# A change to a kernel

A Trainium2 kernel in raw Bass. Each change is traced through the code before it is run; then its result is given, and at the end why.

## The inputs

From the reference program:

~~~python
D_MODEL = 2048
BATCH = 1
SEQ = 256
DEPTH = 1
NSA_HEADS = 16
NSA_KV_GROUPS = 4
NSA_HEAD_DIM = 128
CMP_BLOCK = 32
CMP_STRIDE = 16
SEL_BLOCK = 64
SEL_TOPK = 16
WINDOW = 512
Q_BLOCK = 128
ROPE_THETA = 10000.0
FORCED_SCORE = 1.0e4
SSM_EXPAND = 2
SSM_D_INNER = SSM_EXPAND * D_MODEL
SSM_HEAD_DIM = 64
SSM_HEADS = SSM_D_INNER // SSM_HEAD_DIM
SSM_GROUPS = 8
SSM_STATE = 128
CONV_WIDTH = 4
SSD_CHUNK = 128
XBC_W = SSM_D_INNER + 2 * SSM_GROUPS * SSM_STATE
D_FF = 4 * D_MODEL
EPS = 1e-6
NEG_INF = -1e30
TINY = 1e-30
Q_W = NSA_HEADS * NSA_HEAD_DIM
KV_W = NSA_KV_GROUPS * NSA_HEAD_DIM
NSA_GATE_W = 3 * NSA_HEADS
IN_SIZES = (Q_W, KV_W, KV_W, KV_W, KV_W, KV_W, KV_W, NSA_GATE_W,
            SSM_D_INNER, XBC_W, SSM_HEADS, 2 * D_MODEL)
IN_W = sum(IN_SIZES)
kernel_name = "nsa_mamba2_gated_hybrid_block"
~~~

The reference program's inputs, by name, type and shape:

~~~text
x: float32 [1, 256, 2048]
positions: int32 [1, 256]
norm_mix_w: float32 [1, 2048]
w_in: float32 [1, 2048, 19568]
cmp_pos_k: float32 [1, 32, 128]
cmp_pos_v: float32 [1, 32, 128]
cmp_k_w1: float32 [1, 4096, 128]
cmp_k_w2: float32 [1, 128, 128]
cmp_v_w1: float32 [1, 4096, 128]
cmp_v_w2: float32 [1, 128, 128]
conv_w: float32 [1, 4, 6144]
conv_b: float32 [1, 6144]
dt_bias: float32 [1, 64]
a_log: float32 [1, 64]
ssm_d: float32 [1, 64]
ssm_norm_w: float32 [1, 4096]
w_proj_nsa: float32 [1, 2048, 2048]
w_proj_ssm: float32 [1, 4096, 2048]
w_out: float32 [1, 2048, 2048]
norm_mlp_w: float32 [1, 2048]
w_up: float32 [1, 2048, 8192]
w_down: float32 [1, 8192, 2048]
norm_final_w: float32 [2048]
~~~

## The kernel

This version passes the check below. Parts that the changes do not touch are left out, as marked.

~~~python
from contextlib import ExitStack
import numpy as np
import concourse.bass as bass
from concourse import mybir
F32 = mybir.dt.float32
F32R = mybir.dt.float32r
BF16 = mybir.dt.bfloat16
I32 = mybir.dt.int32
ALU = mybir.AluOpType
ACT = mybir.ActivationFunctionType
AX = mybir.AxisListType
ds = bass.ds
P = 128
S = 256
D = 2048
# ... lines 16 to 30 left out
KT = 16
RING = 4
LEAD = 3
KC0, VC0, KS0, VS0, KW0, VW0 = (D + NC * i for i in range(6))
NG0 = D + 6 * NC
# ... lines 36 to 41 left out
C_KC, C_VC, C_KS, C_VS, C_KW, C_VW, C_AT = 0, 1, 2, 3, 4, 5, 6
C_PA = C_AT + 16
C_X0 = C_PA + 4
C_L1 = C_X0 + 2
C_PB1 = C_L1 + 8
C_L2 = C_PB1 + 4
C_PB2 = C_L2 + 6
C_WO = C_PB2 + 4
C_MLP = C_WO + 4
# ... lines 51 to 57 stand in the diff
E_L2 = E_L1 + 8
# ... lines 59 to 67 stand in the diff
SS_WO = 2 + 2 * SG + 8
def build(nc, a, out):
    ctx = ExitStack()
    with ctx:
        def sb(name, shape, dt=F32, c=ctx):
            return c.enter_context(nc.sbuf_tensor(name, shape, dt))
        def sem(name):
            return ctx.enter_context(nc.semaphore(name))
        acc = [[ctx.enter_context(nc.psum_tensor(f"acc{i}{t}", [P, NC], F32)) for t in range(2)] for i in range(2)]
# ... lines 77 to 84 left out
        LBh = sb("LBh", [P, KT, S], F32R)
        LBl = sb("LBl", [P, KT, S], F32R)
        GA = sb("GA", [P, 2, D])
        GB = sb("GB", [P, 2, D])
        BCT = sb("BCT", [P, KT, S])
        H = BCT[:, :, :].rearrange("p a b -> p (a b)").rearrange("p (t n) -> p t n", t=2)
        XR = sb("XR", [P, 2, NC])
        Y = sb("Y", [P, 2, NC])
        COLS = sb("COLS", [P, 368])
# ... lines 94 to 106 left out
        RS = sb("RS", [P, 4])
# ... lines 108 to 113 left out
        s_mm = sem("group_multiplied")
        s_acc = sem("chunk_evacuated")
        s_xa = sem("act_half_evacuated")
        s_tr = sem("bank_transposed")
        s_tra = sem("event_read_by_act")
        s_trd = sem("event_read_by_dve")
# ... lines 120 to 162 left out
        s_ps = sem("probability_blocks_spread")
        s_gt = sem("gate_tanh_ready")
        s_cw = sem("conv_weights_staged")
        s_ct = sem("conv_tanh_done")
        s_xs = sem("conv_output_ready")
# ... lines 168 to 198 left out
        s_fin = [[sem(f"output_ready{t}{n}") for n in range(2)] for t in range(2)]
        s_wf = sem("final_weights_landed")
        s_out = sem("output_stored")
        w_in = a["w_in"].rearrange("(k p) c -> p k c", p=P)
        def load_group(sp, C, j, w, k0, c0):
            sl = j % RING
            if not (isinstance(C, int) and 8 * C + j < RING):
                sp.wait_ge(s_lo, 8 * C + j - RING + 1)
            sp.dma_start(raw[:, sl, :, :], w[:, ds(k0 + 2 * j, 2), ds(c0, NC)]).then_inc(s_raw[sl], 16)
        def load_chunk(sp, C, w, k0, c0):
            for j in range(8):
                load_group(sp, C, j, w, k0, c0)
        def split_hi(act, C, j):
            sl = j % RING
            act.wait_ge(s_raw[sl], 16 * (2 * C + j // RING + 1))
            if not (isinstance(C, int) and 8 * C + j < RING):
                act.wait_ge(s_mm, 8 * C + j - RING + 1)
            act.activation(hi[:, sl, :, :], raw[:, sl, :, :], ACT.Copy).then_inc(s_hi, 1)
# ... lines 217 to 221 left out
        def slots(eng, split, C, n, hooks, last=False):
            for s in range(n):
# ... lines 224 to 226 left out
                for h in hooks.get(s, ()):
                    h()
        def mm_chunk(pe, C, par, Lh, Ll, hooks, s0=0, need=None, n=NC):
            if not (isinstance(C, int) and C < 2):
                pe.wait_ge(s_acc, C - 1)
            for j in range(8):
                for (se, v) in (need or {}).get(j, ()):
                    pe.wait_ge(se, v)
                mm_group(pe, 8 * C + j, par, j, Lh, Ll, n)
                for h in hooks.get(s0 + j, ()):
                    h()
        def mm_group(pe, g, par, j, Lh, Ll, n=NC):
# ... lines 239 to 249 left out
            x.then_inc(s_mm, 1)
# ... lines 251 to 260 left out
        def pe_event(pe, e, ready=()):
            if not (isinstance(e, int) and e == 0):
                pe.wait_ge(s_tra, 2 * e)
                pe.wait_ge(s_trd, e)
            for (se, v) in ready:
                pe.wait_ge(se, v)
        def pe_turn(pe, e, src, ready=(), banks=None, sm=None):
            if banks is None:
                pe_event(pe, e, ready)
            else:
                for (se, v) in ready:
                    pe.wait_ge(se, v)
            for b in range(2):
                for ct in (2 * b, 2 * b + 1):
                    for t in range(2):
                        x = pe.transpose((banks or TR)[b][:, (ct % 2) * S + t * P:(ct % 2) * S + (t + 1) * P],
                                         src[:, t, ct * P:(ct + 1) * P], identf[:, :])
                x.then_inc(sm or s_tr, 1)
        def act_split_t(act, e, Lh, k0, wc=None, banks=None, sm=None, done=None):
            for b in range(2):
                act.wait_ge(sm or s_tr, 2 * e + b + 1)
                for c in range(2):
# ... lines 283 to 287 left out
                    x = act.activation(o, src, ACT.Copy, scale=wc[:, ct:ct + 1] if wc is not None else 1.0)
                x.then_inc(done or s_tra, 1)
        def dve_split_t(dve, e, Lh, Ll, k0, wc=None, banks=None, sa=None, done=None):
# ... lines 291 to 304 left out
            x.then_inc(done or s_trd, 1)
# ... lines 306 to 310 left out
        def spread_blocks(eng, n, read):
            eng.wait_ge(s_tb, n + 1)
            eng.wait_ge(s_trd, read)
# ... lines 314 to 320 left out
        def act_split_s(act, n, Lh, k0, wc=None, later=0):
            act.wait_ge(s_sp[n % 2], 64 * (n // 2 + 1) + later)
            if wc is None:
                x = act.activation(tokens(Lh, k0), spread(n), ACT.Copy)
            else:
                for ct in range(4):
                    x = act.activation(tokens(Lh, k0 + ct, 1), spread(n, ct), ACT.Copy, scale=wc[:, ct:ct + 1])
            x.then_inc(s_tra, 2)
        def dve_split_s(dve, n, e, Lh, Ll, k0, wc=None):
# ... lines 330 to 337 left out
            x.then_inc(s_trd, 1)
        XCT = sb("XCT", [P, 8, S])
# ... lines 340 to 343 left out
        early = BCT[:, :, :].rearrange("p a s -> p (a s)")
# ... lines 345 to 365 left out
        def QT(r0, r1):
            t, b = r0 // 2, r0 % 2
            return GB[:, t, D - NC + b * S:D - NC + (b + r1 - r0) * S]
        def V_(t, b):
            return V3[:, 2 * t + b, :] if t + b < 2 else GA[:, 1, D - NC:D]
        VCB = GA[0:NCMP, 0, D - NC:D].rearrange("p (g d) -> p g d", g=NG)
# ... lines 372 to 394 left out
        PBT = [BCT[:, 8:12, :].rearrange("p k s -> p (k s)")] * 9 + [TH.rearrange("p a s -> p (a s)")] * 3 + [V3[:, 0:2, :].rearrange("p n c -> p (n c)")] * 4
        PTS = [BCT[:, 12:16, :].rearrange("p k s -> p (k s)")] * 3 + [flat_y]
# ... lines 397 to 419 left out
        MG = (Y, XR)
        PT = XC.rearrange("p a s -> p (a s)").rearrange("p (t n) -> p t n", t=2)
        ZR = XR
        block = ctx.enter_context(nc.Block())
        def last_hooks(hooks):
            last = {8: 6, 9: 7, 10: 8, 12: 9, 13: 9}
            return {last.get(s, s): h for s, h in hooks.items()}
        def heads4(x):
            return x.rearrange("p (h d) -> p h d", h=4)
        def heads8(x):
            return x.rearrange("p (h d) -> p h d", h=8)
        w1v = (GA, GB)
        UB = (TR, acc[1])
        SMG = GA[:, 0, 0:KT * 3 * NH].rearrange("p (k n) -> p k n", k=KT)
# ... lines 434 to 440 stand in the diff
        def _(sp):
            def load_x(n):
                sp.dma_start(GA[:, :, NC * n:NC * (n + 1)], x_rows[:, :, NC * n:NC * (n + 1)]).then_inc(s_x[n], 16)
            load_x(0)
            load_group(sp, C_KC, 0, w_in, 0, KC0)
            load_x(1)
            load_group(sp, C_KC, 1, w_in, 0, KC0)
            load_group(sp, C_KC, 2, w_in, 0, KC0)
            load_x(2)
            load_group(sp, C_KC, 3, w_in, 0, KC0)
            load_group(sp, C_KC, 4, w_in, 0, KC0)
            load_x(3)
            for j in (5, 6, 7):
                load_group(sp, C_KC, j, w_in, 0, KC0)
# ... lines 455 to 459 left out
            for C, c0 in ((C_VC, VC0), (C_KS, KS0), (C_VS, VS0), (C_KW, KW0), (C_VW, VW0)):
                load_chunk(sp, C, w_in, 0, c0)
            with sp.Fori(0, NG) as i:
                for k, c0 in enumerate((0, XBC0 + DI, GATE0, GATE0 + D)):
                    load_chunk(sp, C_AT + 4 * i + k, w_in, 0, c0 + NC * i)
            with sp.Fori(0, 2) as i:
                for k in range(2):
                    load_chunk(sp, C_PA + 2 * i + k, w_na, 0, 2 * NC * i + NC * k)
            load_chunk(sp, C_X0, w_in, 0, XBC0)
            load_chunk(sp, C_X0 + 1, w_in, 0, Z0)
            with sp.Fori(0, 4) as i:
                load_chunk(sp, C_L1 + 2 * i, w_in, 0, XBC0 + NC + NC * i)
                load_chunk(sp, C_L1 + 2 * i + 1, w_in, 0, Z0 + NC + NC * i)
            with sp.Fori(0, 2) as i:
                for k in range(2):
                    load_chunk(sp, C_PB1 + 2 * i + k, w_ss, 0, 2 * NC * i + NC * k)
            with sp.Fori(0, 3) as i:
                load_chunk(sp, C_L2 + 2 * i, w_in, 0, XBC0 + 5 * NC + NC * i)
                load_chunk(sp, C_L2 + 2 * i + 1, w_in, 0, Z0 + 5 * NC + NC * i)
            for s, (c, j) in enumerate(PAIR):
                sp.wait_ge(s_lo, 8 * C_PB2 + s - RING + 1)
                sp.dma_start(raw[:, s % RING, :, :],
                             w_ss[:, KT + 2 * j:KT + 2 * j + 2, NC * c:NC * (c + 1)]).then_inc(s_raw[s % RING], 16)
            for n in range(2, 4):
                load_chunk(sp, C_PB2 + n, w_ss, KT, NC * n)
            for n in range(4):
                load_chunk(sp, C_WO + n, w_ou, 0, NC * n)
            with sp.Fori(0, 4) as i:
                for k in range(4):
                    load_chunk(sp, C_MLP + 8 * i + k, w_up, 0, D * i + NC * k)
                for k in range(4):
# ... lines 491 to 497 stand in the diff
            def rms(n, width, o):
                pool.wait_ge(s_ss, n)
                pool.tensor_tensor(VV[:, 0:2], SS[:, 0:2], inv[:, 0:2] if width == D else inv[:, 2:4], ALU.mult)
                pool.drain()
                pool.tensor_scalar(VV[:, 0:2], VV[:, 0:2], EPS, None, ALU.add)
                pool.drain()
                pool.tensor_tensor(o, VV[:, 0:2], mhalf[:, 0:2], ALU.pow)
                pool.drain().then_inc(s_pow, 1)
# ... lines 506 to 512 left out
            pool.memset(inv[:, 0:2], 1.0 / D)
# ... lines 514 to 545 left out
            rms(2, D, RSX[:, 0:2])
            pool.tensor_scalar(RSX[:, 2:4], RSX[:, 0:2], 0.5, None, ALU.mult).then_inc(s_rx, 1)
            pool.wait_ge(s_trd, 4)
# ... lines 549 to 560 left out
            pool.dma_start(acs_rows.rearrange("(h l) -> h l", h=SH), ACST).then_inc(s_ato, 16)
            def stage_conv(m, tile):
                pool.wait_ge(s_cvp, m + 1)
                taps = COLS[:, CCW:CCW + 192].rearrange("p (i t) -> p i t", i=4)
                pool.tensor_copy(CWs[:, 0:4, :], taps[:, :, ds(tile, 4)]).then_inc(s_cw, 1)
                pool.tensor_copy(CWs[:, 4, :], COLS[:, ds(tile + CCB, 4)]).then_inc(s_cw, 1)
            pool.wait_ge(s_kcr, 2)
            pool.wait_ge(s_vcd, 1)
            pool.wait_ge(s_acc, C_AT)
# ... lines 570 to 582 stand in the diff
                    pool.wait_ge(s_trd, E_AT)
                for kt in range(2):
                    for b in range(2):
                        pool.tensor_copy(VSs[:, kt, b, :], V_(kt, b)[:, HD * i:HD * (i + 1)]).then_inc(s_stage, 1)
                pool.tensor_copy(VCs[0:NCMP, :], VCB[:, i, :]).then_inc(s_stage, 1)
                stage_conv(i, 32 + 4 * i)
                for r in range(4):
                    spread_probs(4 * i + r)
# ... lines 591 to 599 left out
            def skip_term(g, e):
                pool.wait_ge(s_trd, e + 1)
# ... lines 602 to 605 left out
            pool.wait_ge(s_trd, E_X0)
            pool.wait_ge(s_tra, 2 * E_X0)
            pool.wait_ge(s_ato, 16)
            def scan_iteration(t, m, e):
                stage_conv(m, 4 * t)
                load_rows(t)
                if not (isinstance(t, int) and t == 0):
                    rms(2 + 2 * t, NC, RS[:, 0:2])
                stage_scan(t)
                skip_term(t, e + 1)
            scan_iteration(0, 4, E_X0)
# ... lines 617 to 620 left out
            rms(18, NC, RS[:, 0:2])
# ... lines 622 to 630 left out
            pool.tensor_tensor(RS[:, 2:4], VV[:, 0:2], mhalf[:, 0:2], ALU.pow).then_inc(s_pow, 1)
            for n in range(16):
                spread_blocks(pool, 8 + n, E_MLP + n - 1)
            for t in range(2):
                pool.wait_ge(s_v, t + 2)
                pool.tensor_tensor(RS[:, t:t + 1], VV[:, t:t + 1], mhalf[:, 0:1], ALU.pow).then_inc(s_fr, 1)
        @block.tensor
        def _(pe):
# ... lines 639 to 641 left out
            def turn_x(n):
                free = [(s_tra, 2 * n - 2), (s_trd, n - 1)] if n > 1 else []
                pe_turn(pe, E_U + n, GA[:, :, NC * n:NC * (n + 1)], [(s_x[n], 16)] + free, banks=UB[n % 2], sm=s_tr)
            def small(q):
                pe.wait_ge(s_sml, 2)
                o = X7[0:SMALL, 0:S]
                for k in range(4 * q, 4 * q + 4):
                    wh, wl = LBh[:, k, 0:SMALL], LBl[:, k, 0:SMALL]
# ... lines 650 to 709 left out
            mm_chunk(pe, C_KC, 0, LAh, LAl, {0: [lambda: turn_x(2)], 3: [lambda: turn_x(3)]},
                     need={0: [(s_trd, 1)], 2: [(s_trd, 2)], 4: [(s_trd, 3)], 6: [(s_trd, 4)]})
            mm_chunk(pe, C_VC, 1, LAh, LAl, {0: [turn_columns], 2: [lambda: pe_turn(pe, E_KC, XR, [(s_acc, C_KC + 1)])],
                                             6: [lambda: compress(0)], 7: [lambda: compress_fold(0)]})
            mm_chunk(pe, C_KS, 0, LAh, LAl, {1: [compress_k2],
                                             2: [lambda: pe_turn(pe, E_VC, XR, [(s_acc, C_VC + 1)])],
                                             4: [compress_k3], 6: [lambda: compress(1)], 7: [lambda: compress_fold(1)]})
            mm_chunk(pe, C_VS, 1, LAh, LAl, {1: [compress_v2],
                                             2: [lambda: pe_turn(pe, E_KS, Y, [(s_rope, 1)])],
                                             3: [lambda: small(0)], 4: [lambda: small(1)], 5: [lambda: small(2)],
                                             6: [lambda: small(3)]})
            mm_chunk(pe, C_KW, 0, LAh, LAl, {0: [turn_small], 6: [cumsum]})
# ... lines 722 to 726 left out
            mm_chunk(pe, C_VW, 1, LAh, LAl, {0: [turn_cumsums], 2: [lambda: pe_turn(pe, E_KW, Y, [(s_rope, 2)])]})
            pe.wait_ge(s_atc, 1)
            def scores(i, r, e):
                n = 4 * i + r
                pe.wait_ge(s_tra, 2 * e + 2)
                pe.wait_ge(s_trd, e + 1)
# ... lines 733 to 747 left out
            def values(i, r, e):
                pe_event(pe, e)
                pe.wait_ge(s_stage, 5 * i + 5)
                pe.wait_ge(s_ps, 64 * (4 * i + r + 1))
                pt = PTS[i].rearrange("p (a b m j) -> p b m a j", a=4, b=2, m=4)
                for b in range(2):
                    pe.matmul(TR[0][:, 0:S], VSs[:, 0, b, :], pt[:, b, 0:2, :, :], start=(b == 0), stop=False,
                              skip_group_check=True)
                    x = pe.matmul(TR[0][:, P:S], VSs[:, 1, b, :], pt[:, b, 2, :, :], start=False, stop=False,
                                  skip_group_check=True)
                x.then_inc(s_tr, 1)
                pe.matmul(TR[0][:, 0:S].rearrange("p (t q) -> p t q", t=2), VCs[:, :], pt[:, :, 3, :, :], start=False, stop=True,
                          skip_group_check=True).then_inc(s_tr, 1)
            late = {}
            for i in range(0, NG):
# ... lines 763 to 780 stand in the diff
                pe.transpose(X7[:, 2 * P:3 * P], BTg[:, 0:P], identf[:, :])
                for c in range(2):
                    x = pe.matmul(X7[:, c * P:(c + 1) * P], BTg[:, c * P:(c + 1) * P], CTg[:, c * P:(c + 1) * P],
                                  start=True, stop=True)
                x.then_inc(s_cb, 1)
            def scan_state(g):
                pe.wait_ge(s_cbc, g + 1)
                pe.wait_ge(s_xd, g + 1)
# ... lines 789 to 798 left out
            def scan_y1(g):
                pe.wait_ge(s_y0d, g + 1)
                pe.wait_ge(s_w, 2 * g + 2)
                pe.matmul(X6[:, :], BCT[:, g + 8, P:S], ST[:, :], start=True, stop=True)
                scan_y(1).then_inc(s_ey, 1)
            def scan_turn_y(g):
                pe_turn(pe, None, Y, [(s_yn, g + 1)], banks=(X6, X7), sm=s_e3)
# ... lines 806 to 808 left out
            def turn_back(e, m):
                pe_event(pe, e, [(s_xs, m + 2)])
                for t in range(2):
                    for ct in range(4):
                        x = pe.transpose(TR[t][:, ct * P:(ct + 1) * P], XC[:, ct, t * P:(t + 1) * P], identf[:, :])
                    x.then_inc(s_tr, 1)
            def scan_iteration(C, par, e, m, g=None):
                hooks = scan_hooks(g) if g is not None else {}
                hooks[8] = hooks.get(8, []) + [lambda: pe_turn(pe, e, XR, [(s_acc, C + 1)])]
                hooks[15] = [lambda: turn_back(e + 1, m)]
                for k in range(2):
                    mm_chunk(pe, C + k, (par + k) % 2, LAh, LAl, {s - 8 * k: v for s, v in hooks.items() if s // 8 == k})
            scan_iteration(C_X0, C_X0 % 2, E_X0, 4)
            for i in range(0, 4):
                scan_iteration(C_L1 + 2 * i, C_L1 % 2, E_L1 + 2 * i, 5 + i, i)
            for i in range(0, 2):
                for k in range(2):
                    mm_chunk(pe, C_PB1 + 2 * i + k, (C_PB1 + k) % 2, LBh, LBl, {}, need={0: [(s_e3d, 5)]})
            for i in range(0, 3):
                scan_iteration(C_L2 + 2 * i, C_L2 % 2, E_L2 + 2 * i, 9 + i, i + 4)
            hooks = last_hooks(scan_hooks(7))
            pe.wait_ge(s_acc, C_PB2 - 1)
            for s, (c, j) in enumerate(PAIR):
                if s == 6:
                    pe.wait_ge(s_acc, C_PB2)
                if s == 12:
                    pe.wait_ge(s_e3d, 9)
                mm_group(pe, 8 * C_PB2 + s, (C_PB2 + c) % 2, j, LBh, LBl)
                for h in hooks.get(s, ()):
                    h()
            for n in range(2, 4):
                mm_chunk(pe, C_PB2 + n, (C_PB2 + n) % 2, LBh, LBl, {})
            for n in range(4):
# ... lines 842 to 855 stand in the diff
                    mm_chunk(pe, C + k, (C_MLP + k) % 2, LBh, LBl, {}, need={6: [(s_trd, E_MLP)]})
                for k in range(4):
                    if (i, k) == (3, 3):
                        mm_last(C + 7, (C_MLP + 3) % 2)
                    else:
                        mm_chunk(pe, C + 4 + k, (C_MLP + k) % 2, LAh, LAl, {}, need={6: [(s_trd, e + 4)]})
        @block.scalar
        def _(act):
            def take(C, par, o, n=NC, func=ACT.Copy, scale=RSX[:, 0:1]):
                act.wait_ge(s_mm, 8 * C + 8)
                act.activation(o, acc[par][0][:, 0:n], func, scale=scale).then_inc(s_xa, 1)
            def copy_t(e, o):
                act.wait_ge(s_tr, 2 * e + 1)
                act.activation(o, TR[0][:, :].rearrange("p (a s) -> p a s", a=2) if len(o.shape) == 3 else
                               TR[0][:, :].rearrange("p (a k n) -> p a k n", a=2, k=2), ACT.Copy).then_inc(s_tra, 2)
            act.dma_start(NAT[0:16, 4, :], a["norm_mix_w"].rearrange("(k p) -> k p", p=P)).then_inc(s_nw, 16)
            act.wait_ge(s_const, 1)
            act.activation(SS2[:, 0, 0:1], mhalf[:, 0:1], ACT.Copy)
# ... lines 874 to 888 left out
            def sines():
                act.wait_ge(s_ang, 1)
                for half, sc in ((0, -1.0), (1, 1.0)):
                    act.activation(TAB[:, 0, :, 64 * half:64 * half + 64], RR[:, 0, :, :], ACT.Sin, scale=sc).then_inc(s_sin, 1)
                    act.activation(TAB[:, 1, :, 64 * half:64 * half + 64], RR[:, 1, :, :], ACT.Sin).then_inc(s_sin, 1)
            def small_hi():
                act.wait_ge(s_smw, 32)
                act.activation(LBh[:, :, 0:3 * NH], SMG, ACT.Copy).then_inc(s_smh, 1)
                act.activation(LBh[:, :, 3 * NH:SMALL], SMD, ACT.Copy).then_inc(s_smh, 1)
            def copy_small():
                act.wait_ge(s_smm, 1)
                act.activation(SMT, X7[0:SMALL, 0:S], ACT.Copy).then_inc(s_smt, 1)
            def gates_dt():
                act.wait_ge(s_smt, 2)
                act.activation(SM[:, 0, :], X6[:, 0:SMALL], ACT.Copy, scale=RSX[:, 0:1])
                act.drain().then_inc(s_sma, 1)
                act.wait_ge(s_smd, 1)
                act.activation(SM[:, :, 0:3 * NH], SM[:, :, 0:3 * NH], ACT.Tanh, scale=0.5).then_inc(s_dta, 1)
                act.wait_ge(s_small, 16 * N_SMALL)
                act.activation(ROWS[:, 1, :], ROWS[:, 1, :], ACT.Exp).then_inc(s_dta, 1)
            def softplus():
                act.wait_ge(s_dts, 1)
                act.activation(TM[:, 2, :, :], TM[:, 1, :, :], ACT.Exp, scale=-1.0).then_inc(s_dta, 1)
                act.drain()
                act.activation(TM[:, 3, :, :], TM[:, 2, :, :], ACT.Ln, bias=1.0).then_inc(s_dta, 1)
            def copy_cumsums():
                act.wait_ge(s_att, 1)
                act.activation(ACST, X6[0:SH, S:2 * S], ACT.Copy).then_inc(s_atc, 1)
# ... lines 917 to 920 left out
            def first_half(n):
                act.wait_ge(s_cmp, n + 1)
                act.activation(CHF[0:NG * NCMP, :], X7[0:NG * NCMP, P:2 * P], ACT.Copy).then_inc(s_cpa, 1)
            def hidden(n, cnt):
                act.wait_ge(s_hid, cnt)
                act.activation(HT[:, :], X7[:, 0:NG * NCMP], ACT.Tanh, scale=0.5).then_inc(s_hta, 1)
            def take_kc():
                act.wait_ge(s_rx, 1)
                take(C_KC, 0, XR[:, 0, :])
            slots(act, split_hi, C_KC, 8, {2: [lambda: split_x(3)], 3: [lambda: squares_of_x(0)], 4: [lambda: squares_of_x(1)],
                                           7: [take_kc]})
            slots(act, split_hi, C_VC, 8, {2: [lambda: copy_t(E_KC, KV[:, 0:2, :])], 5: [sines], 6: [lambda: first_half(0)], 7: [lambda: take(C_VC, 1, XR[:, 0, :]), lambda: hidden(0, 1)]})
            slots(act, split_hi, C_KS, 8, {2: [lambda: copy_t(E_VC, KV[:, 0:2, :])], 6: [lambda: first_half(1)], 7: [lambda: take(C_KS, 0, XR[:, 0, :]), lambda: hidden(1, 4)]})
            slots(act, split_hi, C_VS, 8, {0: [small_hi], 2: [lambda: copy_t(E_KS, key_cols(0, 0))],
                                           7: [lambda: take(C_VS, 1, V_(0, 0)), copy_small]})
            slots(act, split_hi, C_KW, 8, {1: [gates_dt], 2: [softplus], 7: [lambda: take(C_KW, 0, XR[:, 0, :])]})
            slots(act, split_hi, C_VW, 8, {0: [decay_ends, copy_cumsums], 2: [lambda: copy_t(E_KW, key_cols(1, 0))],
                                           7: [lambda: take(C_VW, 1, V_(0, 1))]})
            def exps(n):
                act.wait_ge(s_nm, n + 1)
                if n:
                    act.wait_ge(s_pb, n)
                for k in range(4):
                    b = k % 2
                    o = probs(k)
                    src = X6[:, S * b:S * (b + 1)] if k < 2 else X7[:, P * b:P * (b + 1)]
                    act.activation(o, src, ACT.Exp, scale=SCALE, bias=NM[:, k:k + 1], accum_out=SUM[:, k:k + 1])
                act.activation(EC[:, :, :], SCB[:, :, :], ACT.Exp).then_inc(s_ex, 1)
            def scale_probs(n):
                act.wait_ge(s_rs, n + 1)
                for k in range(4):
                    x = act.activation(probs(k), probs(k), ACT.Copy, scale=SUM[:, k:k + 1])
                x.then_inc(s_p, 1)
            def head_out(h, e):
                act.wait_ge(s_tr, 2 * e + 2)
                act.activation(LBh[:, h, :], TR[0][:, 0:S], ACT.Copy).then_inc(s_tra, 2)
            def conv(e, m):
                act.wait_ge(s_cw, 2 * m + 2)
                act.wait_ge(s_xs, m + 1)
                for b in range(2):
                    act.wait_ge(s_tr, 2 * e + b + 1)
                    act.activation(TH[:, 2 * b:2 * b + 2, :], TR[b][:, :].rearrange("p (a s) -> p a s", a=2), ACT.Copy)
                    for c in range(2):
                        ct = 2 * b + c
                        x = act.activation(XC[:, ct, :], TR[b][:, c * S:(c + 1) * S], ACT.Identity,
                                           scale=CWs[:, 3, ct:ct + 1], bias=CWs[:, 4, ct:ct + 1])
                    x.then_inc(s_tra, 1)
                    act.drain().then_inc(s_cva, 1)
                act.drain().then_inc(s_trd, 1)
            def conv_tanh(m):
                act.wait_ge(s_cvp, m + 2)
                act.activation(TH[:, :, :], XC[:, :, :], ACT.Tanh).then_inc(s_ct, 1)
            def gate_first(C, par, G, c0):
                take(C, par, G[:, 0, ds(c0, NC)], func=ACT.Tanh, scale=RSX[:, 2:3])
            def gate_second(C, G, c0):
                act.wait_ge(s_acc, C + 1)
                act.activation(G[:, 1, ds(c0, NC)], G[:, 1, ds(c0, NC)], ACT.Tanh, scale=0.5).then_inc(s_gt, 1)
            act.drain().then_inc(s_ex, 1)
            act.wait_ge(s_ato, 16)
            late = {}
            for i in range(NG):
                C, e = C_AT + 4 * i, E_AT + PER_AT * i
                hk, late = late, {}
# ... lines 984 to 1000 stand in the diff
            for i in range(2):
                slots(act, split_hi, C_PA + 2 * i, 16, {} if i else late)
            def take_z(C, par, t):
                take(C, par, ZR[:, 0, :])
                act.wait_ge(s_acc, C + 1)
                act.activation(ZT[:, :, :], ZR[:, :, :], ACT.Tanh, scale=0.5).then_inc(s_zt, 1)
            def token_rows(e):
                for t in range(2):
                    act.wait_ge(s_tr, 2 * e + t + 1)
                    act.activation(XTOK[:, t, :], TR[t][:, :], ACT.Copy).then_inc(s_tra, 1)
# ... lines 1011 to 1013 left out
            def scan_state(g):
                act.wait_ge(s_st, g + 1)
                act.activation(ST[:, :], X7[:, :], ACT.Copy).then_inc(s_stc, 1)
# ... lines 1017 to 1020 left out
            def scan_norm(g):
                act.wait_ge(s_pow, g + 2)
                for t in range(2):
                    x = act.activation(Y[:, t, :], Y[:, t, :], ACT.Copy, scale=RS[:, t:t + 1])
                act.drain().then_inc(s_yn, 1)
            def scan_split(g, k0):
                act.wait_ge(s_pg, g + 1)
                act_split_t(act, g, LBh, k0, NWs, banks=(X6, X7), sm=s_e3, done=s_e3a)
# ... lines 1029 to 1031 left out
            def scan_iteration(C, par, e, m, g=None, k0=None):
                hk = scan_hooks(g, k0) if g is not None else {}
                hk[7] = [lambda: take(C, par, XR[:, 0, :])]
                hk[8] = [lambda: conv(e, m)]
                hk[12] = hk.get(12, []) + [lambda: conv_tanh(m)]
                hk[15] = [lambda: take_z(C + 1, (par + 1) % 2, m), lambda: token_rows(e + 1)]
                slots(act, split_hi, C, 16, hk)
            scan_iteration(C_X0, C_X0 % 2, E_X0, 4)
# ... lines 1040 to 1049 left out
            def residual_squares(C, n):
                act.wait_ge(s_acc, C + 1)
# ... lines 1052 to 1054 left out
            for n in range(4):
                w = COLS[:, CN2 + 4 * n - 4:CN2 + 4 * n]
                slots(act, split_hi, C_WO + n, 8,
                      {4 + (n > 0): [lambda: act_split_s(act, n + 3, LBh, 4 * n - 4, w) if n else act_split_s(act, 3, LAh, 12)], 7: [lambda: residual_squares(C_WO + n, n)]})
            def first_rows(C, par):
                act.wait_ge(s_pow, 10)
                take(C, par, XR[:, 0, :], func=ACT.Relu, scale=RS[:, 2:3])
            def mlp(i, last=False, first=False):
# ... lines 1063 to 1068 left out
                        hk[8 * k + 39] = [lambda k=k: residual_squares(C + 4 + k, k)]
                if first:
                    hk[4] = [lambda: act_split_s(act, 7, LBh, 12, COLS[:, CN2 + 12:CN2 + 16])]
                slots(act, split_hi, C, 64, hk, last)
            mlp(0, first=True)
            with act.Fori(1, 3) as i:
                mlp(i)
            mlp(3, last=True)
            for t in range(2):
# ... lines 1078 to 1089 stand in the diff
                dve.wait_ge(s_xa, xa)
                dve.tensor_scalar(o, acc[par][1][:, 0:n], RSX[:, 1:2], None, ALU.mult).then_inc(s_acc, 1)
            def copy_t(e, o):
                dve.wait_ge(s_tr, 2 * e + 2)
                dve.tensor_copy(o, TR[1][:, :].rearrange("p (a s) -> p a s", a=2) if len(o.shape) == 3 else
                                TR[1][:, :].rearrange("p (a k n) -> p a k n", a=2, k=2)).then_inc(s_trd, 1)
            def rope():
                def hv(x):
# ... lines 1098 to 1100 left out
                dve.tensor_tensor(hv(Y[:, :, :]), hv(XR[:, :, :]), cos, ALU.mult)
                for o, i_ in ((0, 64), (64, 0)):
                    sin = TAB[:, 0, 0:2, o:o + 64].unsqueeze(2).broadcast_to([P, 2, 4, 64])
                    dve.tensor_tensor(hv(T2)[:, :, :, o:o + 64], hv(XR[:, :, :])[:, :, :, i_:i_ + 64], sin, ALU.mult)
# ... lines 1105 to 1226 left out
            def take_rope(C, par, xa):
                take(C, par, XR[:, 1, :], xa)
                dve.drain()
                rope()
            def small_lo():
                for n, (c0, c1, src) in enumerate(((0, 3 * NH, SMG), (3 * NH, SMALL, SMD))):
                    dve.wait_ge(s_smh, n + 1)
                    dve.tensor_tensor(LBl[:, :, c0:c1], src, LBh[:, :, c0:c1].bitcast(F32), ALU.subtract).then_inc(s_sml, 1)
            def take_kc():
                dve.wait_ge(s_rx, 1)
                take(C_KC, 0, XR[:, 1, :], C_KC + 1)
            slots(dve, split_lo, C_KC, 8, {2: [lambda: split_x(3)], 7: [take_kc]})
            slots(dve, split_lo, C_VC, 8, {1: [columns], 2: [lambda: blocks(0, E_KC, CPK)], 3: [angles, lambda: reduce_angles(0)],
                                           4: [lambda: reduce_angles(1)], 6: [lambda: second_half(0)], 7: [lambda: take(C_VC, 1, XR[:, 1, :], C_VC + 1), lambda: hidden(0)]})
# ... lines 1241 to 1267 left out
                dve.drain()
                dve.reciprocal(SUM[:, :], SUM[:, :])
                dve.drain()
                dve.tensor_tensor(SUM[:, :], SUM[:, :], GR[:, n, :], ALU.mult)
                dve.drain()
                dve.tensor_tensor(PC[:, :, 0:NCMP], EC[:, :, :], SUM[:, 4:6].unsqueeze(2).broadcast_to([P, 2, NCMP]), ALU.mult)
                dve.drain().then_inc(s_rs, 1)
            def turn_probs(n):
# ... lines 1276 to 1281 stand in the diff
                    x = dve.transpose(PBT[n].rearrange("p (b h m j) -> p h m b j", b=4, h=2, m=4)[:, h, :, :, :],
                                      PB[:, 512 * h:512 * (h + 1)].rearrange("p (m i b) -> p m b i", m=4, b=4))
                x.then_inc(s_pb, 1)
            def head_out(h, e):
                dve.wait_ge(s_tra, 2 * e + 2)
                dve.tensor_tensor(LBl[:, h, :], TR[0][:, 0:S], LBh[:, h, :].bitcast(F32),
                                  ALU.subtract).then_inc(s_trd, 1)
            def taps(m, k):
                dve.wait_ge(s_cva, 2 * m + 2)
                for ct in range(4):
                    dve.scalar_tensor_tensor(XC[:, ct, k:S], TH[:, ct, 0:S - k], CWs[:, 3 - k, ct:ct + 1],
                                             XC[:, ct, k:S], ALU.mult, ALU.add)
                x = dve.drain()
                if k == 3:
                    x.then_inc(s_cvp, 1)
            def conv_out(m, o):
                dve.wait_ge(s_ct, m + 1)
                dve.scalar_tensor_tensor(o, TH[:, :, :], 1.0, XC[:, :, :], ALU.add, ALU.mult).then_inc(s_xs, 1)
            def gate_out(G, c0, n):
                dve.wait_ge(s_gt, n + 1)
                dve.tensor_scalar(G[:, :, ds(c0, NC)], G[:, :, ds(c0, NC)], 0.5, 0.5, ALU.mult, ALU.add)
            dve.drain().then_inc(s_xs, 1)
            dve.drain().then_inc(s_cvp, 1)
            dve.drain().then_inc(s_e3d, 1)
            late = {}
            for i in range(NG):
                C, e = C_AT + 4 * i, E_AT + PER_AT * i
                hk, late = late, {}
# ... lines 1310 to 1329 stand in the diff
            def mult_gate(C, par, cols):
                dve.wait_ge(s_mm, 8 * C + 8)
                for t in range(2):
                    x = dve.tensor_tensor(GA[:, t, cols], acc[par][t][:, :], GA[:, t, cols], ALU.mult)
                x.then_inc(s_acc, 1)
            for i in range(2):
                C = C_PA + 2 * i
                hk = {} if i else late
                hk[7] = hk.get(7, []) + [lambda: mult_gate(C, C_PA % 2, ds(2 * NC * i, NC))]
                hk[15] = [lambda: mult_gate(C + 1, (C_PA + 1) % 2, ds(2 * NC * i + NC, NC))]
# ... lines 1340 to 1352 left out
            def scan_split(g, k0):
                dve.wait_ge(s_pg, g + 1)
                dve_split_t(dve, g, LBh, LBl, k0, NWs, banks=(X6, X7), sa=s_e3a, done=s_e3d)
# ... lines 1356 to 1381 left out
            def scan_inputs(t, e):
# ... lines 1383 to 1386 left out
                x.then_inc(s_trd, 1)
# ... lines 1388 to 1390 left out
            def scan_iteration(C, par, e, m, xa, t, g=None, k0=None):
                hk = scan_hooks(g, k0) if g is not None else {}
                hk[7] = hk.get(7, []) + [lambda: take(C, par, XR[:, 1, :], xa + 1)]
                hk[9] = hk.get(9, []) + [lambda: taps(m, 1)]
                hk[10] = hk.get(10, []) + [lambda: taps(m, 2)]
                hk[11] = hk.get(11, []) + [lambda: taps(m, 3)]
                hk[12] = [lambda: conv_out(m, XC[:, :, :])]
                hk[15] = [lambda: take(C + 1, (par + 1) % 2, ZR[:, 1, :], xa + 2), lambda: scan_inputs(t, e + 1)]
                slots(dve, split_lo, C, 16, hk)
            def add_gated(groups, par, cols, o, T):
                dve.wait_ge(s_mm, groups)
                for t in range(2):
                    x = dve.tensor_tensor(T[:, t, :], acc[par][t][:, :], GB[:, t, cols], ALU.mult)
                x.then_inc(s_acc, 1)
                dve.drain()
                return dve.tensor_tensor(GA[:, :, cols] if o is None else o[:, :, :], GA[:, :, cols], T[:, 0:2, :], ALU.add)
            scan_iteration(C_X0, C_X0 % 2, E_X0, 4, XA_X0, 0)
# ... lines 1408 to 1415 left out
            def merge(n, groups):
                add_gated(groups, (C_PB2 + n) % 2, slice(NC * n, NC * n + NC), MG[n % 2], MG[n % 2])
# ... lines 1418 to 1420 left out
            hk[13] = hk.get(13, []) + [lambda: merge(0, 8 * C_PB2 + 14)]
# ... lines 1422 to 1428 left out
            def add_residual(C, par, n):
                dve.wait_ge(s_mm, 8 * C + 8)
                for t in range(2):
                    x = dve.tensor_tensor(H[:, t, NC * n:NC * (n + 1)], acc[par][t][:, :], H[:, t, NC * n:NC * (n + 1)], ALU.add)
                x.then_inc(s_acc, 1)
# ... lines 1434 to 1437 left out
            for n in range(4):
                w = COLS[:, CN2 + 4 * n - 4:CN2 + 4 * n]
                slots(dve, split_lo, C_WO + n, 8,
                      {4 + (n > 0): [lambda: dve_split_s(dve, n + 3, E_WO + n - 1, LBh, LBl, 4 * n - 4, w) if n else
                           dve_split_s(dve, 3, E_PB2 + 3, LAh, LAl, 12)],
                       7: [lambda: add_residual(C_WO + n, (C_WO + n) % 2, n), lambda: turn_residual(n)]})
            def row_variance(n):
# ... lines 1445 to 1447 left out
                dve.tensor_scalar(VV[:, 0:2], SS[:, 0:2], 1.0 / D, EPS, ALU.mult, ALU.add).then_inc(s_v, 1)
            row_variance(SS_WO)
            def mlp_rows(n, C, par, xa):
                dve.wait_ge(s_xa, xa)
                dve.wait_ge(s_pow, 10)
                dve.tensor_scalar(XR[:, 1, :], acc[par][1][:, :], RS[:, 3:4], 0.0, ALU.mult, ALU.max).then_inc(s_acc, 1)
                dve.drain()
                dve.tensor_tensor(Y[:, :, :], XR[:, :, :], XR[:, :, :], ALU.mult)
                dve.drain()
                turn_blocks(dve, n, Y)
            def weigh(k):
                dve.wait_ge(s_wf, 16)
                dve.drain()
                cols = slice(NC * k, NC * (k + 1))
                dve.tensor_tensor(GB[:, :, cols], H[:, :, cols], GA[:, 0:1, cols].broadcast_to([P, 2, NC]), ALU.mult)
                dve.drain().then_inc(s_hw, 1)
            def mlp(i, last=False, first=False):
                C, e = C_MLP + 8 * i, E_MLP + 4 * i
                hk = {}
                for k in range(4):
# ... lines 1468 to 1471 left out
                    if last and k < 3:
                        hk[8 * k + 39].append(lambda k=k: weigh(k))
                if first:
                    hk[4] = [lambda: dve_split_s(dve, 7, E_WO + 3, LBh, LBl, 12, COLS[:, CN2 + 12:CN2 + 16])]
# ... lines 1476 to 1480 left out
            c3 = slice(3 * NC, 4 * NC)
            def last_variance(t):
                dve.wait_ge(s_ss, SS_WO + 7 + t)
                dve.tensor_reduce(SS[:, t:t + 1], SS2[:, t, :], AX.X, ALU.add)
                dve.drain()
                dve.tensor_scalar(VV[:, t:t + 1], SS[:, t:t + 1], 1.0 / D, EPS, ALU.mult, ALU.add).then_inc(s_v, 1)
            for t, done, v in ((0, s_l0, 1), (1, s_mm, 8 * C_END)):
                dve.wait_ge(done, v)
                dve.tensor_tensor(H[:, t, c3], acc[(C_END - 1) % 2][t][:, :], H[:, t, c3], ALU.add).then_inc(s_la, 1)
# ... lines 1490 to 1498 stand in the diff
_WHOLE = ("x", "positions", "norm_final_w")
def kernel(**inputs):
    import concourse.bacc as bacc
    from concourse.bass_utils import run_bass_kernel_spmd
    nc = bacc.Bacc("TRN2", target_bir_lowering=False, num_devices=1)
    arrays, args = {}, {}
    for name in _INS:
        v = np.ascontiguousarray(inputs[name])
# ... lines 1507 to 1513 left out
    out = nc.dram_tensor("out", (1, S, D), F32, kind="ExternalOutput").ap()
# ... lines 1515 to 1517 left out
~~~

## The check

Each version is built for the chip and then run in the instruction-level simulator with its race detector on. The run must end, and the outputs must be finite and agree with the reference within bounds. A version can fail by a data race, a semaphore race, a deadlock, NaN or inf, wrong values, a read of memory that it has not written, or a refusal by the build. The simulator fills memory that was never written with NaN and refuses most reads of bytes that still belong to an earlier tile.

## Change 1, to the kernel above

~~~diff
--- before.py
+++ after.py
@@ -51,7 +51,7 @@
 C_END = C_MLP + 32
 C_END = C_MLP + 32
 E_U, E_KC, E_VC, E_KS, E_KW, E_AT = 0, 4, 5, 6, 7, 8
-EQ, EBC, EPV = 0, 1, 2
+EQ, EBC, EPV = 0, (1, 1, 1, 5), (2, 2, 2, 1)
 PER_AT = 6
 E_X0 = E_AT + 4 * PER_AT
 E_L1 = E_X0 + 2
@@ -59,9 +59,9 @@
 E_PB2 = E_L2 + 6
 E_WO = E_PB2 + 4
 E_MLP = E_WO + 4
-SL_S = ((12, 19, 25, 30),) * 3 + ((12, 17, 22, 27),)
-A_MAX, A_SUM, A_MUL, A_TURN, A_PV = 1, 3, 4, 5, 9
-SL_Q, SL_BC = 10, 17
+SL_S = ((12, 19, 25, 30),) * 3 + ((12, 16, 20, 24),)
+A_MAX, A_EXP, A_SUM, A_MUL, A_TURN, A_PV = 1, 2, 4, 5, 6, 11
+SL_Q, SL_BC = 10, (17, 17, 17, 38)
 N_SMALL = 16
 XA_X0 = C_PA
 XA_UP = XA_X0 + 16
@@ -434,7 +434,7 @@
         SMD = GA[:, 1, 0:KT * SH].rearrange("p (k n) -> p k n", k=KT)
         SMT = TH.rearrange("p a s -> p (a s)")[0:SMALL, 0:S]
         x_rows = a["x"][0].rearrange("(t p) d -> p t d", p=P)
-        HALF = (slice(0, D // 2), slice(D // 2, D))
+        PART = ((slice(0, 1024), slice(1024, D)), (slice(0, 1280), slice(1280, D)))
         out_rows = out[0].rearrange("(t p) d -> p t d", p=P)
         PAIR = [(c, j) for c in range(2) for j in range(6)] + [(c, j) for c in range(2) for j in (6, 7)]
         @block.sync
@@ -491,7 +491,7 @@
                     load_chunk(sp, C_MLP + 8 * i + 4 + k, w_dn, KT * i, NC * k)
             for t, n in ((0, 1), (0, 0), (1, 0)):
                 sp.wait_ge(s_fin[t][n], 1)
-                sp.dma_start(out_rows[:, t, HALF[n]], GB[:, t, HALF[n]]).then_inc(s_out, 16)
+                sp.dma_start(out_rows[:, t, PART[t][n]], GB[:, t, PART[t][n]]).then_inc(s_out, 16)
             sp.wait_ge(s_out, 64)
         @block.gpsimd
         def _(pool):
@@ -570,13 +570,13 @@
             def spread_probs(n):
                 pool.wait_ge(s_pb, n + 1)
                 if n:
-                    pool.wait_ge(s_tr, 2 * (E_AT + EPV + 6 * ((n - 1) // 4) + (n - 1) % 4) + 2)
+                    pool.wait_ge(s_tr, 2 * (E_AT + EPV[(n - 1) // 4] + PER_AT * ((n - 1) // 4) + (n - 1) % 4) + 2)
                 for a in range(4):
                     pool.dma_start(PTS[n // 4][:, S * a:S * (a + 1)],
                                    PBT[n][32 * a:32 * (a + 1), :].rearrange("i (b n) -> i b n", b=4)).then_inc(s_ps, 16)
             for i in range(NG):
                 if i:
-                    pool.wait_ge(s_tr, 2 * (E_AT + EPV + 6 * (i - 1) + 3) + 2)
+                    pool.wait_ge(s_tr, 2 * (E_AT + EPV[i - 1] + PER_AT * (i - 1) + 3) + 2)
                 else:
                     pool.wait_ge(s_tr, 2 * E_AT)
                     pool.wait_ge(s_tra, 2 * E_AT)
@@ -763,18 +763,18 @@
                 C, e = C_AT + 4 * i, E_AT + PER_AT * i
                 hooks, late = late, {}
                 hooks.setdefault(SL_Q, []).append(lambda i=i, e=e: pe_turn(pe, e + EQ, Y, [(s_rope, i + 3)]))
-                hooks.setdefault(SL_BC, []).append(lambda C=C, e=e: pe_turn(pe, e + EBC, XR, [(s_acc, C + 2)]))
+                (hooks if i < 3 else late).setdefault(SL_BC[i] % 32, []).append(lambda C=C, e=e, i=i: pe_turn(pe, e + EBC[i], XR, [(s_acc, C + 2)]))
                 for r in range(4):
                     hooks.setdefault(SL_S[i][r], []).append(lambda i=i, r=r, e=e: scores(i, r, e + EQ))
                 for r in range(4):
                     s = SL_S[i][r] + A_PV
-                    (hooks if s < 32 else late).setdefault(s % 32, []).append(lambda i=i, r=r, e=e: values(i, r, e + EPV + r))
+                    (hooks if s < 32 else late).setdefault(s % 32, []).append(lambda i=i, r=r, e=e: values(i, r, e + EPV[i] + r))
                 for k in range(4):
                     mm_chunk(pe, C + k, (C_AT + k) % 2, LAh, LAl,
                              {s - 8 * k: v for s, v in hooks.items() if s // 8 == k})
             for i in range(0, 2):
                 for k in range(2):
-                    mm_chunk(pe, C_PA + 2 * i + k, (C_PA + k) % 2, LBh, LBl, {} if i or k else late, need={7: [(s_trd, E_X0)]})
+                    mm_chunk(pe, C_PA + 2 * i + k, (C_PA + k) % 2, LBh, LBl, {} if i or k else late, need={7: [(s_trd, E_X0 - 1)]})
             def scan_cb(g):
                 pe.wait_ge(s_e3d, g + 1)
                 BTg, CTg = BCT[:, g, :], BCT[:, g + 8, :]
@@ -842,14 +842,14 @@
                 mm_chunk(pe, C_WO + n, (C_WO + n) % 2, LAh, LAl, {}, need={6: [(s_trd, E_PB2 + 4)]})
             def mm_last(C, par):
                 pe.wait_ge(s_acc, C - 1)
-                for j in range(6):
+                for j in range(4):
                     mm_group(pe, 8 * C + j, par, j, LAh, LAl)
-                for j in (6, 7):
+                for j in range(4, 8):
                     x = mm_rows(pe, 8 * C + j, par, j, 0, LAh, LAl)
                 x.then_inc(s_l0, 1)
-                for j in (6, 7):
+                for j in range(4, 8):
                     x = mm_rows(pe, 8 * C + j, par, j, 1, LAh, LAl)
-                x.then_inc(s_mm, 2)
+                x.then_inc(s_mm, 4)
             for i in range(0, 4):
                 C, e = C_MLP + 8 * i, E_MLP + 4 * i
                 for k in range(4):
@@ -984,17 +984,18 @@
                 for s, f in ((7, lambda C=C: take(C, C_AT % 2, XR[:, 0, :])),
                              (SL_Q, lambda e=e: copy_t(e + EQ, QT(0, 2).rearrange("p (a s) -> p a s", a=2))),
                              (15, lambda C=C: take(C + 1, (C_AT + 1) % 2, XR[:, 0, :])),
-                             (SL_BC, lambda e=e, i=i: conv(e + EBC, i)),
-                             (SL_BC + 4, lambda i=i: conv_tanh(i)),
+                             (SL_BC[i], lambda e=e, i=i: conv(e + EBC[i], i)),
+                             (SL_BC[i] + 4, lambda i=i: conv_tanh(i)),
                              (23, lambda C=C, i=i: gate_first(C + 2, C_AT % 2, GA, NC * i)),
                              (24, lambda C=C, i=i: gate_second(C + 2, GA, NC * i)),
                              (31, lambda C=C, i=i: gate_first(C + 3, (C_AT + 1) % 2, GB, NC * i)),
                              (31, lambda C=C, i=i: gate_second(C + 3, GB, NC * i))):
-                    hk[s] = hk.get(s, []) + [f]
+                    h = hk if s < 32 else late
+                    h[s % 32] = h.get(s % 32, []) + [f]
                 for r in range(4):
                     n, s0 = 4 * i + r, SL_S[i][r]
-                    for s, f in ((s0 + A_MAX, lambda n=n: exps(n)), (s0 + A_MUL, lambda n=n: scale_probs(n)),
-                                 (s0 + A_PV, lambda n=n, e=e, r=r: head_out(n, e + EPV + r))):
+                    for s, f in ((s0 + A_EXP, lambda n=n: exps(n)), (s0 + A_MUL, lambda n=n: scale_probs(n)),
+                                 (s0 + A_PV, lambda n=n, e=e, r=r, i=i: head_out(n, e + EPV[i] + r))):
                         h = hk if s < 32 else late
                         h[s % 32] = h.get(s % 32, []) + [f]
                 slots(act, split_hi, C, 32, hk)
@@ -1078,12 +1079,11 @@
                 act.wait_ge(s_la, t + 1)
                 act.activation(XC[:, 2 * t:2 * t + 2, :].rearrange("p a s -> p (a s)"), H[:, t, 3 * NC:4 * NC],
                                ACT.Square, accum_out=SS2[:, t, 3:4]).then_inc(s_ss, 1)
-            for t, n in ((0, 0), (1, 1)):
                 act.wait_ge(s_hw, t + 4)
                 act.wait_ge(s_fr, t + 1)
-                act.activation(GB[:, t, HALF[n]], GB[:, t, HALF[n]], ACT.Copy, scale=RS[:, t:t + 1]).then_inc(s_fin[t][n], 1)
+                act.activation(GB[:, t, PART[t][1]], GB[:, t, PART[t][1]], ACT.Copy, scale=RS[:, t:t + 1]).then_inc(s_fin[t][1], 1)
             act.wait_ge(s_fin[1][1], 1)
-            act.dma_start(out_rows[:, 1, HALF[1]], GB[:, 1, HALF[1]]).then_inc(s_out, 16)
+            act.dma_start(out_rows[:, 1, PART[1][1]], GB[:, 1, PART[1][1]]).then_inc(s_out, 16)
         @block.vector
         def _(dve):
             def take(C, par, o, xa, n=NC):
@@ -1276,6 +1276,8 @@
                 dve.wait_ge(s_p, n + 1)
                 if n:
                     dve.wait_ge(s_ps, 64 * n)
+                if n == 9:
+                    dve.drain()
                 if n == 12:
                     dve.wait_ge(s_stage, 20)
                 for h in range(2):
@@ -1310,20 +1312,21 @@
                 for s, f in ((7, lambda C=C: take_rope(C, C_AT % 2, C + 1)),
                              (SL_Q, lambda e=e: copy_t(e + EQ, QT(2, 4).rearrange("p (a s) -> p a s", a=2))),
                              (15, lambda C=C: take(C + 1, (C_AT + 1) % 2, XR[:, 1, :], C + 2)),
-                             (SL_BC + 1, lambda i=i: taps(i, 1)), (SL_BC + 2, lambda i=i: taps(i, 2)),
-                             (SL_BC + 3, lambda i=i: taps(i, 3)),
-                             (SL_BC + 5, lambda i=i: dve.wait_ge(s_ps, 64 * 9) if i == 2 else None),
-                             (SL_BC + 5, lambda i=i: conv_out(i, BCT[:, 4 * i:4 * i + 4, :])),
+                             (SL_BC[i] + 1, lambda i=i: taps(i, 1)), (SL_BC[i] + 2, lambda i=i: taps(i, 2)),
+                             (SL_BC[i] + 3, lambda i=i: taps(i, 3)),
+                             (SL_BC[i] + 5 + 2 * (i == 2), lambda i=i: dve.wait_ge(s_ps, 64 * 9) if i == 2 else None),
+                             (SL_BC[i] + 5 + 2 * (i == 2), lambda i=i: conv_out(i, BCT[:, 4 * i:4 * i + 4, :])),
                              (23, lambda C=C, i=i: take(C + 2, C_AT % 2, GA[:, 1, NC * i:NC * (i + 1)], C + 3)),
                              (27, lambda i=i: gate_out(GA, NC * i, 2 * i)),
                              (31, lambda C=C, i=i: take(C + 3, (C_AT + 1) % 2, GB[:, 1, NC * i:NC * (i + 1)], C + 4)),
                              (31, lambda i=i: gate_out(GB, NC * i, 2 * i + 1))):
-                    hk[s] = hk.get(s, []) + [f]
+                    h = hk if s < 32 else late
+                    h[s % 32] = h.get(s % 32, []) + [f]
                 for r in range(4):
                     n, s0 = 4 * i + r, SL_S[i][r]
                     for s, f in ((s0 + A_MAX, lambda n=n: maxima(n)), (s0 + A_SUM, lambda n=n: factors(n)),
                                  (s0 + A_TURN, lambda n=n: turn_probs(n)),
-                                 (s0 + A_PV, lambda n=n, e=e, r=r: head_out(n, e + EPV + r))):
+                                 (s0 + A_PV, lambda n=n, e=e, r=r, i=i: head_out(n, e + EPV[i] + r))):
                         h = hk if s < 32 else late
                         h[s % 32] = h.get(s % 32, []) + [f]
                 slots(dve, split_lo, C, 32, hk)
@@ -1490,9 +1493,8 @@
                 dve.drain()
                 dve.tensor_tensor(GB[:, t, c3], H[:, t, c3], GA[:, 0, c3], ALU.mult).then_inc(s_hw, 1)
                 last_variance(t)
-            for t, n in ((0, 1), (1, 0)):
                 dve.wait_ge(s_fr, t + 1)
-                dve.tensor_scalar(GB[:, t, HALF[n]], GB[:, t, HALF[n]], RS[:, t:t + 1], None, ALU.mult).then_inc(s_fin[t][n], 1)
+                dve.tensor_scalar(GB[:, t, PART[t][0]], GB[:, t, PART[t][0]], RS[:, t:t + 1], None, ALU.mult).then_inc(s_fin[t][0], 1)
 _INS = ["x", "positions", "norm_mix_w", "w_in", "cmp_pos_k", "cmp_pos_v", "cmp_k_w1", "cmp_k_w2", "cmp_v_w1",
         "cmp_v_w2", "conv_w", "conv_b", "dt_bias", "a_log", "ssm_d", "ssm_norm_w", "w_proj_nsa", "w_proj_ssm",
         "w_out", "norm_mlp_w", "w_up", "w_down", "norm_final_w"]
~~~

### Trace

1. The hunks, in order.
 - `EBC = (1,1,1,5)` and `EPV = (2,2,2,1)`: TR events per group i.
 - `SL_S[3]` becomes (12,16,20,24). The offsets become MAX 1, EXP 2, SUM 4, MUL 5, TURN 6, PV 11. `SL_BC[3]` is 38.
 - `PART` replaces `HALF`: row tile 1 splits at 1280. SP stores use it.
 - Pool waits on `s_tr` use the tuples.
 - PE: i=3 BC turn goes to `late`; the PA need falls to `E_X0 - 1`.
 - `mm_last`: four whole groups, four split by rows, `s_mm` +4.
 - ACT: `exps` moves; hooks beyond 31 go to `late`; the tail is reassigned.
 - DVE: a drain for n == 9; `conv_out` for i=2 two slots later; the same late rule; the tail merged.

2. Event numbers against PE order. For i=0: Q at slot 10 (event 0), BC at 17 (1), values at 23, 30, 36, 41, so late 4 and 9 (2 to 5). The next Q at slot 10 follows late 9. For i=3: Q 10, values 23, 27, 31, 35 (late 3), numbered 1 to 4, then BC at 38 (late 6), numbered 5. Program order matches numbering everywhere. ACT and DVE place the matching reads at the same slots, also by `s % 32`. Six events per group are retained.

3. Can `s_trd` be met by the wrong increment, since `conv` has `act.drain().then_inc(s_trd, 1)`? The i=3 BC turn runs `pe_event`, which waits `s_tra` 2e and `s_trd` e for e = E_X0-1. All DVE head increments precede its `s_tr`, and ACT's increment follows that. The next DVE increment needs a turn that waits for `s_trd` E_X0. Both sides are ordered.

4. PA operands. Head 15 has event E_AT+18+4 = E_X0-2, so its DVE increment makes `s_trd` E_X0-1, exactly the new need at j=7. For j=6, heads 12 and 13 are needed: `values(3,3)` at PA slot 3 already waited `s_trd` E_X0-2, covering heads through 14. The DVE head increment itself waits for ACT's LBh write through `s_tra`. The lower need is exact.

5. Can the late hooks wait for each other forever? PA slot 3: PE values(15), ACT and DVE `head_out(15)`. Slot 6: PE BC, ACT `conv(3)`. DVE 7 holds `taps(3,1)` before `mult_gate`, then 8, 9; ACT 10 tanh; DVE 11 `conv_out(3)`. Splits run LEAD = 3 groups ahead; splitting group h+3 needs only groups below h multiplied, so PE reaches slots 3 and 6. `hk[15] =` overwrites no late entry, and `hk[7]` appends.

6. Probability chain. For i<3, r=0: scores 12, maxima 13, exp 14, factors 16, multiply 17, turn 18, values 23. Exp(1) at 21 waits `s_pb` 1 from slot 18. The r=3 exp is late 0, multiply late 3, turn late 4. At DVE slot 31 turn(2) is appended before maxima(3); at late 4 head_out(2) precedes turn(3), and values(2) needs only spread(2), which waits for values(1) at 30. No cycle.
 For i=3: maxima(13) at 17 now precedes turn(12) at 18, while factors(12) is at 16. Exp(13) at ACT 18 waits `s_pb` 13, so PB, EC and SUM are not overwritten early. Turn(15) at 30 waits spread(14), which waits values(13) at 27. The bodies of `scores` and `maxima` are partly left out; their further waits cannot be read. That is the weakest point of this order.

7. Pool indexes. Spread 12 uses n-1=11: E_AT+2+12+3, the event of values(11). Spread 13 uses E_AT+1+18+0, values(12). The loop wait for i=3 uses EPV[2]+12+3. All match step 2.

8. TH serves as PBT[9..11] and the convolution buffer. In i=2, `conv_out` moves to 24 and reads TH; turn(9) at 25 writes it on the same engine. Is the overlap open? `if n == 9: dve.drain()` stands before the transpose. `conv_out(2)` writes BCT[8:12], the bytes of PBT[0..8]; `s_ps` 64*9 covers their DMA reads, and spread(8) waits only for turn 18 and values(7) at late 9.
 `conv(3)` writes TH at late 6. Values(11) waited `s_ps` 64*12, and the later `s_tr` carries that to ACT.

9. The delayed XR. For i=3, XR holds `take(C+1)` from slot 15 until PA slot 6. The printed PA hooks write only GA, and the next XR take is at slot 7 of X0. `conv_out(3)` writes BCT[12:16], whose PTS[2] use ended with values(11). `scan_cb` first runs after X0's `turn_back`, which waits `s_xs` 6. CWs: stage 3 needs `s_cvp` 4 from taps(2,3); stage 4 needs 5 from taps(3,3), now later but still before X0's conv needs it.

10. QT in GB columns 1536 up is overwritten at i=3 slot 31. Scores(15) is at 24, and ACT waited `s_nm` 16 at 26. GA's staged values are overwritten at 23; turn(12) waited `s_stage` 20, and ACT learned that through `s_pb` 13 at slot 18.

11. `mm_last`. Four groups raise `s_mm` to 8C+4. Splitting group 7 into slot 3 needs 8C+7-3 = 8C+4, reached. All four ring slots stay held until +4, giving 8C+8; no later group wants one. Row tile 0 lies in acc[..][0], its own bank, read after `s_l0` while PE writes acc[..][1]. No bank collision follows. `mm_rows` is left out; it is already called with a row index and j.

12. The tail. `weigh` gives `s_hw` 3; t adds one, so `t + 4` is exact. For t=0: ACT Square needs `s_la` 1, DVE variance needs that Square, Pool's `s_fr` 1 needs `s_v` 2, then both scale. ACT waits for nothing of t=1 before it. ACT scales [1024,2048) or [1280,2048), including DVE's c3 product through `s_hw`; DVE scales [0,1024) or [0,1280), all from drained `weigh`. The ranges are disjoint and complete. SP stores (0,1), (0,0), (1,0); ACT stores (1,1) after its own `s_fin`. Four DMAs give 64.

13. Weighing. No fault follows from the printed lines. The riskiest new access is turn(9) writing TH one slot after the delayed `conv_out(2)`, closed by `dve.drain()`; next is the i=3 maxima before the previous turn, partly hidden. A pass is expected.

Verdict before the run: it passes the check (chance of passing: 84 in 100).

### Result

The version passed the check. It also gave the right result on a Trainium2 chip.

## Why change 1 passed

A near version failed with a data race:

~~~text
RaceCondition: Single-core race (core 0)
WRITE(XCT) without proper synchronization with prior op READ(XCT) which is DVE instruction #450, but this WRITE is only synchronized with DVE instructions through #448.
Prior Instruction I-16191 : DVE TensorScalarPtr wait:S[conv_tanh_done]>=3 out=[dt.float32@BCT_set+2048:[[4096, 128], [1, 1024]]] in=[dt.float32@XCT_set+1024:[[2048, 128], [1, 1024]], 1, dt.float32@XCT_set:[[2048, 128], [1, 1024]]] op0=AluOpType.add reverse0=False op1=AluOpType.mult reverse1=False apply_transpose=False is_tensor_scalar_addr=False is_scalar_tensor_tensor=True is_tensor_tensor_scan=False negate_second_output=False  update:S[conv_output_ready]++1
[cut]
~~~

From that version to this one:

~~~diff
--- before.py
+++ after.py
@@ -1277,4 +1277,6 @@
                 if n:
                     dve.wait_ge(s_ps, 64 * n)
+                if n == 9:
+                    dve.drain()
                 if n == 12:
                     dve.wait_ge(s_stage, 20)
~~~

The tightest place is DVE's reuse of `TH` inside group i=2. `conv_out(2)` reads `TH` and `XC`, and `turn_probs(9)` then transposes into `PBT[9]`, which is `TH`.

Before the change, `conv_out(2)` sat at slot 22, ahead of `factors(9)` in the same slot, and the turn was at 24. The closing `dve.drain().then_inc(s_rs, 1)` of `factors` thus lay between them, and its `s_rs` led through `scale_probs` to the turn's `s_p` wait. Now `A_SUM` 4 puts `factors(9)` at 23, `+ 2 * (i == 2)` puts `conv_out(2)` at 24, and `A_TURN` 6 puts the turn at 25. The turn's waits on `s_p` and `s_ps` prove nothing about the read at 24.

`if n == 9: dve.drain()` closes it, and it is all that separates the near version. The message names the read: DVE #450, waiting `conv_tanh_done>=3`, with inputs in `XCT_set`. Its printed part does not name the WRITE's instruction; the one added `dve.drain()`, which removes the fault, stands directly before the transpose of `turn_probs(9)`, the next write of `TH` in the printed DVE hooks.

The message supplies the deciding rule: the checker does not take DVE program order as ordering a write after a read. The near version on a chip: not run.

The trace in hindsight. The forecast was right. Step 8 decided it: slot 24 against 25, closed by the added drain. It does not say what ordered the pair before the change, namely the drain that ends `factors(9)`.

Step 9 is false as worded: "The printed PA hooks write only GA". The late hooks also run there and write `LBh`, `LBl`, `TH`, `XC` and, through `conv_out(3)`, `BCT`. None printed writes `XR`, so its conclusion stands.

The recounted slots, events and semaphore values of the other steps agree with the code. Step 6 left the hidden bodies of `scores` and `maxima` open, and step 11 left `mm_rows` open; the passing run settles both for the checker, and the chip run gave the right result.

To carry over. When hooks on one engine are moved to other slots and a buffer has two uses there, find the drain or semaphore chain that lay between the old read and the new write, and check that it still lies between them.
